# A change to a kernel

A Trainium2 kernel in Tile. Each change is traced through the code before it is run; then its result is given, and at the end why.

## The inputs

From the reference program:

~~~python
D_MODEL = 1024
BATCH = 1
SEQ = 1024
DEPTH = 2
PLE_DIM = 256
N_EVEN = (DEPTH + 1) // 2
N_ODD = DEPTH // 2
SSD_HEADS = 16
SSD_HEAD_DIM = 64
SSD_INNER = SSD_HEADS * SSD_HEAD_DIM
SSD_GROUPS = 2
SSD_HPG = SSD_HEADS // SSD_GROUPS
SSD_STATE = 128
SSD_CONV = 4
SSD_CHUNK = 128
SSD_XBC = SSD_INNER + 2 * SSD_GROUPS * SSD_STATE
SC_DIM = 1024
SC_CONV = 3
MIX_IN = SSD_INNER + SSD_XBC + SSD_HEADS + 3 * SC_DIM
MIX_OUT = SSD_INNER + SC_DIM
ATTN_HEADS = 16
ATTN_KV_HEADS = 4
ATTN_GROUP = ATTN_HEADS // ATTN_KV_HEADS
ATTN_HEAD_DIM = 64
WINDOW = 128
ATTN_BLOCK = 128
QKV_DIM = (ATTN_HEADS + 2 * ATTN_KV_HEADS) * ATTN_HEAD_DIM
D_FF = ((8 * D_MODEL + 3 * 256 - 1) // (3 * 256)) * 256
ALPHA = (2 * DEPTH) ** 0.25
BETA = (8 * DEPTH) ** -0.25
LN_EPS = 1e-5
RMS_EPS = 1e-5
kernel_name = 'hybrid_ssd_shortconv_swa_deepnorm'
~~~

The reference program's inputs, by name, type and shape:

~~~text
x: float32 [1, 1024, 1024]
p: float32 [2, 1, 1024, 256]
w_in_mix: float32 [1, 1024, 5648]
ssd_conv_w: float32 [1, 4, 1536]
ssd_conv_b: float32 [1, 1536]
ssd_dt_bias: float32 [1, 16]
ssd_a_log: float32 [1, 16]
ssd_d: float32 [1, 16]
ssd_norm_w: float32 [1, 1024]
sc_conv_w: float32 [1, 3, 1024]
w_out_mix: float32 [1, 2048, 1024]
w_qkv: float32 [1, 1024, 1536]
b_qkv: float32 [1, 1536]
attn_sinks: float32 [1, 16]
w_o: float32 [1, 1024, 1024]
b_o: float32 [1, 1024]
ln_mix_g: float32 [2, 1024]
ln_mix_b: float32 [2, 1024]
w_ffn_gate: float32 [2, 1024, 2816]
w_ffn_up: float32 [2, 1024, 2816]
w_ffn_down: float32 [2, 2816, 1024]
ln_ffn_g: float32 [2, 1024]
ln_ffn_b: float32 [2, 1024]
w_ple: float32 [2, 256, 1024]
w_ple_gate: float32 [2, 1024, 1024]
b_ple_gate: float32 [2, 1024]
~~~

## The kernel

This version passes the check below. Parts that the changes do not touch are left out, as marked.

~~~python
from contextlib import ExitStack
import concourse.bass as bass
import concourse.tile as tile
from concourse import mybir
from concourse._compat import with_exitstack
F32 = mybir.dt.float32
F32R = mybir.dt.float32r
AF = mybir.ActivationFunctionType
ALU = mybir.AluOpType
AX = mybir.AxisListType
PSUM = bass.MemoryType.PSUM
P = 128
NT = 1024
HB = 512
# ... lines 15 to 21 stand in the diff
EPS = 1e-5
NEG = -1.0e30
_VEC = [("conv_w", 48), ("conv_b", 12), ("ssd_d", 8), ("norm_w", 8), ("sc_w", 24), ("b_q", 8), ("b_k", 2), ("b_o", 8),
        ("ln_mix_g", 16), ("ln_mix_b", 16), ("ln_ffn_g", 16), ("ln_ffn_b", 16), ("b_ple", 16)]
VC = {}
_n = 0
for _name, _k in _VEC:
    VC[_name] = _n
    _n += _k
NVEC = _n
# ... lines 32 to 34 left out
def trunk(ctx: ExitStack, tc: tile.TileContext, xT, pT, w_in, w_dt, w_out, w_q, w_k, w_v, w_o, w_gate, w_up, w_down,
          w_pg, w_p, vecs, rows, consts, sel, out, dbg=None):
    nc = tc.nc
    V = nc.vector
    G = nc.gpsimd
    A = nc.scalar
    T = nc.tensor
    cpool = ctx.enter_context(tc.tile_pool(name="cpool", bufs=1))
    xpool = ctx.enter_context(tc.tile_pool(name="xpool", bufs=16))
    wpool = ctx.enter_context(tc.tile_pool(name="wpool", bufs=3))
    spool = ctx.enter_context(tc.tile_pool(name="spool", bufs=2))
    room = {}
    def open_rooms(*names):
        for n in names:
            c = ExitStack()
            kw = {"space": PSUM} if n.startswith("ps") else {"side": "right"}
            room[n] = c, c.enter_context(tc.tile_pool(name="room_" + n, bufs=8 if n == "r" else 1, reuse_waits="tile", **kw))
    def close_rooms(*names):
        for n in names:
            room.pop(n)[0].close()
    def pool(stack, name, bufs=1, side=None):
        return stack.enter_context(tc.tile_pool(name=name, bufs=bufs, side=side, reuse_waits="tile"))
    def bank(tag, name):
        if "ps8" in room:
            return room["ps8"][1].tile([P, HB], F32, tag="ps", name=name, bufs=8)
        return room["ps"][1].tile([P, HB], F32, tag=tag, name=name, bufs={"g": 2, "c": 1, "a": 3, "b": 2}[tag])
    gtags, gcount = ["g", "g", "c"], [0]
    cst = cpool.tile([P, 640], F32, name="cst")
    ident, tri, mask, ones = cst[:, 0:128], cst[:, 128:256], cst[:, 256:512], cst[:, 512:640]
    vec = cpool.tile([P, NVEC], F32, name="vec")
    row = cpool.tile([P, NROW], F32, name="row")
    mean = cpool.tile([P, P], F32, name="mean")
# ... lines 67 to 73 stand in the diff
    def hs(H):
        return slice(H * HB, (H + 1) * HB)
    def f4(pool, name, tag="f"):
        return (pool or room["r"][1]).tile([P, NT], F32, tag=tag, name=name)
    open_rooms("r", "ps")
    def x4(name, pool=None, tag="x"):
        return (pool or xpool).tile([P, 2, HB], F32R, tag=tag, name=name)
    def gps(name="g"):
        gcount[0] += 1
        return bank(gtags[gcount[0] % len(gtags)], name)
    def split(X, src, lo_eng=None):
        A.copy(X[:, 0, :], src)
        (lo_eng or V).tensor_sub(X[:, 1, :], src, X[:, 0, :].bitcast(F32))
    count = [0]
    wpools = [wpool]
    lo_eng = [V, G]
    def unit(ap, parts=1, at=None):
        k = count[0]
        count[0] += 1
        with tc.high_priority() if k >= 5 else ExitStack():
            st = spool.tile([P, KT, P], F32, tag="st", name="st")
            if at is None:
                wpools.append(wpools.pop(0))
            W = (at or wpools[-1]).tile([P, 2, KT, P], F32R, tag="w", name="W")
            for i in range(parts):
                ks = slice(i * KT // parts, (i + 1) * KT // parts)
                nc.sync.dma_start(st[:, ks], ap[:, ks])
                A.copy(W[:, 0, ks], st[:, ks])
                lo_eng[k % len(lo_eng)].tensor_sub(W[:, 1, ks], st[:, ks], W[:, 0, ks].bitcast(F32))
        return W
    def mm3(ps, W, i, X, first, last):
        T.matmul(ps, W[:, 0, i, :], X[:, 0, :], start=first, stop=False)
        T.matmul(ps, W[:, 0, i, :], X[:, 1, :], start=False, stop=False)
        T.matmul(ps, W[:, 1, i, :], X[:, 0, :], start=False, stop=last)
    def col(W, X, H, ps=None):
        ps = ps or gps()
        for i in range(KT):
            mm3(ps, W, i, X[i][H], i == 0, i == KT - 1)
        return ps
    def stt(out, in0, scalar, in1, op0, op1, eng=None):
        return (eng or V).scalar_tensor_tensor(out=out, in0=in0, scalar=scalar, in1=in1, op0=op0, op1=op1)
    def lag_order(n, lag):
        seq = []
        for i in range(n + lag):
            if i < n:
                seq.append((i, 0))
            if i >= lag:
                seq.append((i - lag, 1))
        return seq
    def dump(name, aps):
        if dbg is not None and name in dbg:
            for i, a in enumerate(aps):
                nc.sync.dma_start(dbg[name][i], a)
    class Norm:
        def __init__(self, pool, r, dst, g, b, base, X, new=None, centered=False):
            self.new, self.centered = new, centered
            self.pool, self.r, self.dst, self.g, self.b, self.base, self.X = pool, r, dst, g, b, base, X
# ... lines 131 to 137 stand in the diff
                sq = self.pool.tile([P, HB], F32, tag="lnt", name="lnt", bufs=2)
                A.activation(sq, rm, AF.Square)
                V.tensor_add(self.q[H], self.q[H], sq)
        def add(self, H, m):
            r, h = self.r, hs(H)
            if self.centered:
                return self.square(H, m)
            if m == 0:
                self.s[H] = self.pool.tile([P, HB], F32, tag="lns", name="lns", bufs=2)
            elif m == 1:
                V.tensor_add(self.s[H], r[0][:, h], r[1][:, h])
            elif m <= 3:
                V.tensor_add(self.s[H], self.s[H], r[m][:, h])
            if m == 3:
                sr = self.pool.tile([P, HB], F32R, tag="lnt", name="lnr", bufs=2)
                A.copy(sr, self.s[H])
                pp = bank("b", "lnp")
                T.matmul(pp, mean_r, sr, start=True, stop=True)
                self.piv[H] = pp
                stt(self.s[H], pp, -4.0, self.s[H], ALU.mult, ALU.add)
                for j in range(4):
                    V.tensor_sub(r[j][:, h], r[j][:, h], pp)
                    self.square(H, j)
            elif m > 3:
                V.tensor_sub(r[m][:, h], r[m][:, h], self.piv[H])
                self.square(H, m)
                V.tensor_add(self.s[H], self.s[H], r[m][:, h])
        def finish(self, H):
            r, h, X, dst = self.r, hs(H), self.X, self.dst
            rs = bank("a", "lnw")
            if self.centered:
                T.matmul(rs, mean, self.q[H], start=True, stop=True)
                sd = self.q[H]
                A.activation(sd, rs, AF.Sqrt, bias=eps)
                V.reciprocal(out=rs, in_=sd)
                return self.scale(H, rs)
            dl = bank("a", "lnd")
            T.matmul(dl, mean, self.s[H], start=True, stop=True)
            T.matmul(rs, mean, self.q[H], start=True, stop=True)
            d2 = self.pool.tile([P, HB], F32, tag="lnt", name="lnt", bufs=2)
            A.activation(d2, dl, AF.Square)
            sd = self.q[H]
            V.tensor_tensor(out=sd, in0=rs, in1=d2, op=ALU.subtract)
            A.activation(sd, sd, AF.Sqrt, bias=eps)
            for j in range(KT):
                V.tensor_sub(r[j][:, h], r[j][:, h], dl)
                if j == 3:
                    V.reciprocal(out=rs, in_=sd)
            self.scale(H, rs)
        def scale(self, H, rs):
            r, h, X, dst = self.r, hs(H), self.X, self.dst
            for j in range(KT):
                if dst[j] is None:
                    dst[j] = f4(None, f"r{j}")
                stt(r[j][:, h], r[j][:, h], vcol(self.g, self.base + j), rs, ALU.mult, ALU.mult)
                A.activation(dst[j][:, h], r[j][:, h], AF.Identity, bias=vcol(self.b, self.base + j))
                X[j][H] = self.new(j, H) if self.new else x4(f"x{j}{H}")
                split(X[j][H], dst[j][:, h], G if j % 2 == 0 else V)
    B11, B21, B22, T1, T3, T4, T2 = range(7)
    NPAIR = NFF // 2 - 1
    def ffn_half(w, H, X, sg, hC):
        wg, wu, f = w
        pg = col(wg, X, H)
        with tc.high_priority():
            A.activation(sg, pg, AF.Silu)
        pu = col(wu, X, H)
        with tc.high_priority():
            V.tensor_tensor(out=sg, in0=sg, in1=pu, op=ALU.mult)
            nc.sync.dma_start(hC[H, f], sg)
    def ffn_first(layer, X, tp, norm, extra):
        hC = tc.dram_tile([2, 2, P, HB], F32, name=f"hC{layer}")
        wpools[:] = [wpool]
        w = [(unit(w_gate[layer, 0]), unit(w_up[layer, 0]), 0),
             (unit(w_gate[layer, 1]), unit(w_up[layer, 1], at=extra[0]), 1)]
# ... lines 212 to 216 left out
    def ffn(layer, first, X, r, X2):
        w01, hC, (wq, cq) = first
        hT = tc.dram_tile([7, NPAIR, P, HB], F32, name=f"hT{layer}")
        xs = tc.dram_tile([KT, P, NT], F32, name=f"xs{layer}")
        xc = tc.dram_tile([KT, P, NT], F32, name=f"xc{layer}")
# ... lines 222 to 225 left out
        def two(pl, name, tag="T"):
            return pl.tile([P, 2, 2, HB], F32R, tag=tag, name=name)
# ... lines 228 to 236 left out
        for k in range(4):
# ... lines 238 to 243 left out
            for src, pl, to, eng in ((b, tb, Tb, V), (a, ta, Ta, G)):
# ... lines 245 to 250 left out
                t = two(pl, f"T{k}")
                sv = src.rearrange("p (b n) -> p b n", b=2)
                A.copy(t[:, :, 0, :], sv)
                eng.tensor_sub(t[:, :, 1, :], sv, t[:, :, 0, :].bitcast(F32))
                to.append((t[:, 0], t[:, 1]))
        Bv = {B11: [X[k][0] for k in range(4)], B21: [X[4 + k][0] for k in range(4)], B22: [X[4 + k][1] for k in range(4)],
              T1: [t[0] for t in Ta], T3: [t[1] for t in Ta], T4: [t[0] for t in Tb], T2: [t[1] for t in Tb]}
        def cast_sub(W, src, eng=None):
            A.copy(W[:, 0], src)
            (eng or V).tensor_sub(W[:, 1], src, W[:, 0].bitcast(F32))
        def weights(ap0, ap1):
            with tc.high_priority():
                a = spool.tile([P, KT, P], F32, tag="st", name="st")
                nc.sync.dma_start(a, ap0)
                b = spool.tile([P, KT, P], F32, tag="st", name="st")
                nc.sync.dma_start(b, ap1)
                def w8(name):
                    return wpool.tile([P, 2, KT, P], F32R, tag="w", name=name)
                lo, hi = slice(0, 4), slice(4, 8)
                wA = w8("wA")
# ... lines 271 to 276 left out
                wS = w8("wS")
# ... lines 278 to 280 left out
                wV = w8("wV")
                cast_sub(wV, b)
            return {B11: (wA, 0), B21: (wA, 4), T2: (wS, 0), B22: (wS, 4), T1: (wU, 0), T3: (wV, 0), T4: (wV, 4)}
        def prod(ps, Ws, which, first):
            W, o = Ws[which]
            for k in range(4):
                x = Bv[which][k]
                for j, (l, xl) in enumerate(((0, 0), (0, 1), (1, 0))):
                    T.matmul(ps, W[:, l, o + k, :], x[:, xl, :], start=first and k == 0 and j == 0, stop=k == 3 and j == 2,
                             skip_group_check=True)
        def seven(Ws, kind):
            c1_, c2_ = f4(None, "c1"), f4(None, "c2")
            h0, h1 = slice(0, HB), slice(HB, NT)
            def hp(f, *a, **k):
                with tc.high_priority():
                    f(*a, **k)
            x, y, z = bank("a", "px"), bank("a", "py"), bank("a", "pz")
            prod(x, Ws, B11, True)
            hp(A.copy, c1_[:, h0], x)
            prod(y, Ws, B21, True)
            hp(V.tensor_add, c1_[:, h0], c1_[:, h0], y)
            prod(x, Ws, T2, False)
            hp(A.copy, c1_[:, h1], x)
            prod(z, Ws, T1, True)
            hp(A.copy, c2_[:, h1], z)
            prod(x, Ws, T3, False)
            hp(V.tensor_add, c2_[:, h1], c2_[:, h1], x)
            if kind == "swap":
                prod(x, Ws, T4, False)
                prod(z, Ws, B22, False)
            else:
                prod(z, Ws, B22, False)
            hp(V.tensor_add, c1_[:, h1], c1_[:, h1], z)
            if kind != "swap":
                prod(x, Ws, T4, False)
            return c1_, c2_, x
        def load_t(src):
            t = f4(xpool, "tf", "x").rearrange("p (b n) -> p b n", b=2)
            nc.gpsimd.dma_start(t, src.rearrange("b p n -> p b n"))
            return t
        xsum = wq.tile([P, 2, NT], F32, tag="w", name="xsum")
        def token_steps():
            acc, new = xsum[:, 0], xsum[:, 1]
            nc.gpsimd.dma_start(acc, xs[0])
            for k in range(1, KT):
# ... lines 326 to 331 stand in the diff
                A.copy(acc[:, hs(H)], pm)
# ... lines 333 to 339 stand in the diff
            f = 2 * q + 2
            h0, h1 = slice(0, HB), slice(HB, NT)
            g1, g2, px = seven(weights(w_gate[layer, f], w_gate[layer, f + 1]), "")
            with tc.high_priority():
                A.activation(g1, g1, AF.Silu)
                A.activation(g2[:, h1], g2[:, h1], AF.Silu)
                A.activation(g2[:, h0], px, AF.Silu)
            if q:
# ... lines 348 to 354 stand in the diff
            V.tensor_tensor(out=u1, in0=u1, in1=g1, op=ALU.mult)
            def keep(t, at, n=2):
                nc.sync.dma_start(hT[at:at + n, q].rearrange("b p n -> p b n"), t.rearrange("p (b n) -> p b n", n=HB))
            keep(u2, B21)
            keep(u1[:, h0], B11, 1)
            next(token, None)
            n1, n2 = f4(xpool, "n1", "x"), f4(xpool, "n2", "x")
            V.tensor_sub(n1[:, h0], u1[:, h1], u1[:, h0])
            V.tensor_sub(n1[:, h1], u2[:, h1], u1[:, h1])
            V.tensor_sub(n2[:, h1], u2[:, h1], n1[:, h0])
            V.tensor_sub(n2[:, h0], u2[:, h0], n2[:, h1])
            keep(n1, T1)
            keep(n2, T4)
        c1.close()
        cq.close()
# ... lines 370 to 389 stand in the diff
                A.copy(t[:, :, 0], st)
                V.tensor_sub(t[:, :, 1], st, t[:, :, 0].bitcast(F32))
            return t
# ... lines 393 to 427 stand in the diff
                    st = spool.tile([P, KT, P], F32, tag="st", name="st")
                    for i in range(2):
                        src = w_down[layer, 2 * (q0 + 2 * kp + i) + 2 + j].rearrange("p (m e) c -> p m e c", e=2)[:, :, 0, :]
                        nc.sync.dma_start(st[:, 4 * i:4 * i + 4], src)
                    return w8(st, "wd", kp, (B11, B21)[j])
            raws, s1s = [], []
            def raw_load():
                with tc.high_priority() if ch else ExitStack():
# ... lines 436 to 452 stand in the diff
                if which == T2:
                    s1s.append(xpool.tile([P, 2, 4, P], F32, tag="x", name="s1"))
                    V.tensor_add(s1s[kp], a21, a22)
                    V.tensor_sub(a21, a11, a21)
                    V.tensor_sub(a11, s1s[kp], a11)
                    return a11
                if which == B22:
                    V.tensor_sub(a12, a12, a11)
                return {T1: s1s[kp], T3: a21, B22: a12, T4: a22}[which]
# ... lines 462 to 553 stand in the diff
            for H in range(2):
                pw = bank("a", "pw")
                hi, lo = Wp[m // 4]
                for i in range(2):
                    k = 2 * (m % 4) + i
                    T.matmul(pw, hi[:, k, :], PX[i][H][:, 0, :], start=i == 0, stop=False)
                    T.matmul(pw, hi[:, k, :], PX[i][H][:, 1, :], start=False, stop=False)
# ... lines 561 to 567 stand in the diff
                st = spool.tile([P, KT, P], F32, tag="st", name="st")
                nc.sync.dma_start(st, w_pg[layer, m])
                hi, lo = [xpool.tile([P, KT, P], F32R, tag="x", name=n) for n in ("wh", "wl")]
# ... lines 571 to 584 stand in the diff
            sg = tp.tile([P, HB], F32, tag="ft", name="sgm", bufs=2)
            n = HB // 2 if newX is None and (m, H) == (MT - 1, 1) else HB
            for c in range(0, HB, n):
                rc = r[m][:, H * HB + c:H * HB + c + n]
                for i in range(KT):
                    for j, (l, xl) in enumerate(((0, 0), (0, 1), (1, 0))):
                        T.matmul(ps[:, c:c + n], W[m][l][:, i, :], X[i][H][:, xl, c:c + n], start=i == j == 0,
                                 stop=i == KT - 1 and j == 2)
                with tc.high_priority():
                    A.activation(sg[:, c:c + n], ps[:, c:c + n], AF.Sigmoid, bias=vcol("b_ple", layer * 8 + m))
                    V.tensor_tensor(out=sg[:, c:c + n], in0=sg[:, c:c + n], in1=pw[:, c:c + n], op=ALU.mult)
                    V.tensor_add(rc, rc, sg[:, c:c + n])
                nc.gpsimd.dma_start(spill[m, :, H * HB + c:H * HB + c + n], rc)
            if newX is not None:
                newX[m][H] = x4(f"x{m}{H}")
                split(newX[m][H], r[m][:, hs(H)])
    def ffn_ple(layer, first, X, r, spill, more):
# ... lines 602 to 609 stand in the diff
        lo_eng[:] = [V, G]
        close_rooms("ps8")
        open_rooms(*(["r", "ps"] if more else []))
        return X3
    def residual(ra, m, pl, src):
        ra[m] = f4(pl, f"ra{m}")
        nc.sync.dma_start(ra[m], src)
    def out_proj(Ws, X, r, norm, lag, scale=1.0, then=None):
        W = {}
        for m, H in lag_order(MT, lag):
            if H == 0:
                for i in range(3) if m == 0 else [m + 2] if m + 2 < MT else []:
                    W[i] = unit(Ws(i))
                if then is not None:
                    then(m)
            ps = col(W[m], X, H)
            with tc.high_priority():
                if scale == 1.0:
                    V.tensor_tensor(out=r[m][:, hs(H)], in0=r[m][:, hs(H)], in1=ps, op=ALU.add)
                else:
                    stt(r[m][:, hs(H)], r[m][:, hs(H)], scale, ps, ALU.mult, ALU.add)
            if norm is not None:
                if H == 0:
                    norm.add(0, m)
                elif m >= 2:
                    norm.add(1, m - 2)
                if (m, H) == (MT - 1, 0):
                    norm.finish(0)
        if norm is not None:
            norm.add(1, MT - 2)
            norm.add(1, MT - 1)
    def empty():
        return [[None, None] for _ in range(KT)]
    X = empty()
    xf = [f4(None, f"xf{j}") for j in range(KT)]
    early = []
    for H in range(2):
        for j in range(KT):
            nc.sync.dma_start(xf[j][:, hs(H)], xT[j].rearrange("p a b -> p (a b)")[:, hs(H)])
            if H == 0 and j in (0, 2):
                early.append(unit(w_in[8 + j // 2], 2 - j // 2))
            X[j][H] = x4(f"x{j}{H}")
            split(X[j][H], xf[j][:, hs(H)], V)
        if H == 0:
            nc.sync.dma_start(vec, vecs)
    YS = [None] * 8
    ysc = [None] * 8
    with ExitStack() as mctx:
        tcm = pool(mctx, "tcm")
        def t2(name):
            return tcm.tile([P, HB], F32, tag="t2", name=name, bufs=3)
        sctx = ExitStack()
        prectx = ExitStack()
# ... lines 663 to 666 left out
        V.tensor_scalar_mul(out=cwh, in0=vec[:, VC["conv_w"]:VC["conv_w"] + 60], scalar1=0.5)
# ... lines 668 to 670 left out
        def steps():
# ... lines 672 to 678 left out
            A.copy(Wdt[:, :, 0:16], wst)
            G.tensor_sub(Wdt[:, :, 16:32], wst, Wdt[:, :, 0:16].bitcast(F32))
            sst = f4(prep, "pre").rearrange("p (a b) -> p a b", b=P)
            nc.sync.dma_start(sst[:48], sel)
            A.copy(SEL[:48], sst[:48])
            dtT = [ts.tile([32, HB], F32, name="dtT", tag="h", bufs=3) for _ in range(2)]
# ... lines 685 to 743 left out
        def xbc_tiles(ns, Ws=None):
# ... lines 745 to 747 left out
            for H, n, W, pre, o in [(H, *a) for H in range(2) for a in zip(ns, Ws, pres, os)]:
                ps = col(W, X, H)
                A.copy(pre[:, hs(H)], ps)
                acc = o[:, hs(H)]
# ... lines 752 to 759 left out
        def ssd(g):
# ... lines 761 to 763 left out
            for Q in range(4):
# ... lines 765 to 767 left out
                for ci in range(2):
# ... lines 769 to 771 left out
                    tp = bank("b", "xst")
# ... lines 773 to 781 left out
                    if c < NCH - 1:
                        xw = ts.tile([P, HB], F32, tag="xw", name="xw")
                        V.tensor_tensor(out=xw.rearrange("p (h d) -> p h d", d=64), in0=v, in1=hb(dx), op=ALU.mult)
                        bp2 = bank("b", "bt")
                        T.transpose(bp2[:, 0:P], Bt_[:, cs], ident)
                        Btok = ts.tile([P, P], F32, tag="btok", name="btok", bufs=2)
                        A.copy(Btok, bp2[:, 0:P])
                        sp = bank("b", "st")
                        T.matmul(sp, Btok, xw, start=True, stop=True)
                        hn = ts.tile([P, HB], F32, tag="h", name="h", bufs=3)
                        if hprev is None:
                            A.copy(hn, sp)
                        else:
                            V.tensor_tensor(out=hn.rearrange("p (h d) -> p h d", d=64),
                                            in0=hprev.rearrange("p (h d) -> p h d", d=64), in1=hb(cd), op=ALU.mult)
                            V.tensor_tensor(out=hn, in0=hn, in1=sp, op=ALU.add)
                        hprev = hn
                qs = slice(Q * 256, (Q + 1) * 256)
                for p in range(4):
                    j = 4 * g + p
                    gp = bank("a", "seg")
# ... lines 803 to 806 left out
                    M = ts.tile([P, HB], F32, tag="m", name="m", bufs=3)
                    for k in range(2):
                        for ci in range(2):
                            a = (2 * Q + ci) * 16 + 8 * g + 2 * p + k
                            o = slice(k * 256 + ci * P, k * 256 + (ci + 1) * P)
                            V.tensor_scalar(out=M[:, o], in0=gp[:, o], scalar1=acs[:, a:a + 1], scalar2=0.0,
                                            op0=ALU.subtract, op1=ALU.min)
                    A.activation(M, M, AF.Exp)
                    V.tensor_tensor(out=M.rearrange("p (k q) -> p k q", k=2), in0=M.rearrange("p (k q) -> p k q", k=2),
                                    in1=cbm.rearrange("p c l -> p (c l)").unsqueeze(1).broadcast_to([P, 2, 256]), op=ALU.mult)
                    yd = bank("a", "yd")
# ... lines 818 to 821 left out
                    yo = bank("a", "yo")
                    lo = P if Q == 0 else 0
                    for ci in range(2):
                        if hin[ci] is not None:
# ... lines 826 to 831 left out
                    stt(y, y, vcol("ssd_d", j), yd[:, 0:256], ALU.mult, ALU.add)
                    V.tensor_tensor(out=e2[:, lo:], in0=e2[:, lo:], in1=yo[:, lo:256], op=ALU.mult)
                    V.tensor_add(y[:, lo:], y[:, lo:], e2[:, lo:])
        def group(g):
            if g == 0:
                YS[0:2] = xbc_tiles((0, 1), early)
# ... lines 838 to 843 left out
        lo_eng[:] = [G]
# ... lines 845 to 847 left out
        cctx = ExitStack()
        def centres():
            cp = pool(cctx, "cen", bufs=2, side="right")
            units = [(l, f) for l in range(2) for f in range(NFF)]
            ts_ = {}
            for i in range(len(units) + 1):
                if i < len(units):
                    l, f = units[i]
                    ts_[i] = cp.tile([P, KT, P], F32, tag="c", name="dc")
                    nc.gpsimd.dma_start(ts_[i], w_down[l, f])
                if i >= 1:
# ... lines 859 to 864 stand in the diff
            if j == 2:
                sctx.close()
                ysp = pool(mctx, "ysp", bufs=6)
            Wc, Wh, Wb = unit(w_in[28 + j]), unit(w_in[36 + j]), unit(w_in[20 + j])
            pre = f4(prep, "spre")
            o = f4(bcp[0] if j < 2 else ysp, f"ysc{j}")
            ysc[j] = o
            for H in range(2):
                pc = col(Wc, X, H)
                t = t2("c")
                A.copy(t, pc)
# ... lines 876 to 880 left out
                V.tensor_tensor(out=pre[:, hs(H)], in0=t, in1=ph, op=ALU.mult)
                acc = o[:, hs(H)]
                A.activation(acc, pre[:, hs(H)], AF.Copy, scale=vcol("sc_w", j * 3 + 2))
                for s in (1, 2):
                    lo, hi = max(H * HB, s), (H + 1) * HB
                    stt(o[:, lo:hi], pre[:, lo - s:hi - s], vcol("sc_w", j * 3 + 2 - s), o[:, lo:hi], ALU.mult, ALU.add)
                pb = col(Wb, X, H)
                V.tensor_tensor(out=acc, in0=acc, in1=pb, op=ALU.mult)
# ... lines 889 to 891 left out
        lo_eng[:] = [V, G]
        for _ in cs:
# ... lines 894 to 896 left out
        rctx = ExitStack()
# ... lines 898 to 905 left out
        def rms(g, q):
            for H in range(2):
                vp = bank("b", "rms")
                T.matmul(vp, ones, q[H], start=True, stop=True)
                A.activation(q[H], vp, AF.Sqrt, bias=eps, scale=1.0 / 512.0)
                V.reciprocal(out=q[H], in_=q[H])
                for jj in range(4):
                    m = 4 * g + jj
                    y = YS[m][:, hs(H)]
                    stt(y, y, vcol("norm_w", m), q[H], ALU.mult, ALU.mult)
        for g in range(2):
            q = [tcm.tile([P, HB], F32, tag="rq", name="rq", bufs=2) for _ in range(2)]
            for jj in range(4):
                m = 4 * g + jj
                W = unit(w_in[m])
# ... lines 921 to 925 left out
                for H in range(2):
                    th = t2("zt")
                    A.activation(th, zps[H], AF.Tanh, scale=0.5)
                    stt(th, th, 1.0, zps[H], ALU.add, ALU.mult)
                    y = YS[m][:, hs(H)]
                    stt(y, th, 0.5, y, ALU.mult, ALU.mult)
# ... lines 932 to 953 left out
        for H in range(2):
# ... lines 955 to 957 left out
    X = empty()
    norm = Norm(Tp, ra, r, "ln_mix_g", "ln_mix_b", 0, X)
    out_proj(lambda m: w_out[m, 0], XY, ra, norm, LAG)
    first = ffn_first(0, X, Tp, norm, extra)
# ... lines 962 to 964 left out
    X = ffn_ple(0, first, X, r, xmid, True)
    def attend(m, t, jj, q, kh, kl, vt, o, ta):
# ... lines 967 to 987 left out
        V.tensor_tensor(out=es, in0=sk, in1=nm, op=ALU.subtract)
        V.tensor_scalar_mul(out=nm, in0=nm, scalar1=-1.0)
# ... lines 990 to 994 left out
        V.tensor_tensor(out=den, in0=den, in1=es, op=ALU.add)
        V.reciprocal(out=den, in_=den)
# ... lines 997 to 1000 left out
        for hd in range(2):
            tp = bank("b", "pt")
# ... lines 1003 to 1016 left out
    with ExitStack() as actx:
# ... lines 1018 to 1022 left out
        for t in range(2):
            W = unit(w_k[t])
# ... lines 1025 to 1039 left out
        for b in range(8):
            ps = gps("v")
            H, o = b // 4, (b % 4) * P
            for i in range(KT):
                wv = Wv[i // 4].rearrange("p l (k n) m -> p l k (n m)", n=2)
                xh, xl = X[i][H][:, 0, o:o + P], X[i][H][:, 1, o:o + P]
# ... lines 1046 to 1051 left out
        for m in range(MT):
            t = m // 4
            W = unit(w_q[m])
# ... lines 1055 to 1078 left out
    X = empty()
# ... lines 1080 to 1083 left out
    norm = Norm(Tp, ra, r, "ln_mix_g", "ln_mix_b", 8, X)
    out_proj(lambda m: w_o[m], XO, ra, norm, LAG, then=reload)
    first = ffn_first(1, X, Tp, norm, extra)
# ... lines 1087 to 1150 left out
def build(d, dbg_names=()):
# ... lines 1152 to 1154 left out
    for name in _ARGS:
        arrays[f"in_{name}"] = d[name]
        args.append(nc.dram_tensor(f"in_{name}", d[name].shape, F32, kind="ExternalInput").ap())
    args.append(nc.dram_tensor("out_0_dram", (KT, P, NT), F32, kind="ExternalOutput").ap())
    dbg = {n: nc.dram_tensor("dbg_" + n, (KT, P, NT), F32, kind="ExternalOutput").ap() for n in dbg_names}
# ... lines 1160 to 1169 left out
~~~

## The check

Each version is built for the chip and then run in the instruction-level simulator with its race detector on. The run must end, and the outputs must be finite and agree with the reference within bounds. A version can fail by a data race, a semaphore race, a deadlock, NaN or inf, wrong values, a read of memory that it has not written, or a refusal by the build. The simulator fills memory that was never written with NaN and refuses most reads of bytes that still belong to an earlier tile. Tile gives a tile its slot at its first write; tiles of one tag take their slots in the order in which the code first writes them, while other ready work may be reordered; a deadlock over slots is found when the kernel is built. The race detector takes semaphore waits and drains, with what follows from them, as order. Queue order serves between TensorE's matmuls and transposes, except in the row-tile case below; on another engine it does not order a compute instruction's write after an earlier compute instruction's read, whatever the distance. It also counts as data races, when nothing orders them, two engines on one PSUM bank and 32-partition quadrant, reads included; two matmuls from different row tiles of one tiling mode into one bank and quadrant; and two Pool instructions in which different Q7 cores both read or both write the same 16 partitions, the cores being counted from each operand's start partition. A wait on an engine's compute instruction covers its earlier compute instructions. Most reads of SBUF or PSUM bytes last written under another tensor's name are refused, padding included.

## Change 1, to the kernel above

~~~diff
--- before.py
+++ after.py
@@ -15,7 +15,7 @@
 KT = 8
 MT = 8
 LAG = 4
-PLAG = 6
+PLAG = 4
 NFF = 22
 NCH = 8
 ALPHA = 4.0 ** 0.25
@@ -67,7 +67,7 @@
     mean_r = cpool.tile([P, P], F32R, name="mean_r")
     eps = cpool.tile([P, 1], F32, name="eps")
     V.memset(eps, EPS)
-    cen = vec[:, 0:2 * NFF].rearrange("p (l n) -> p l n", l=2)
+    cen = vec[:, 0:64].rearrange("p (l n) -> p l n", l=2)
     def vcol(name, i):
         c = VC[name] + i
         return vec[:, c:c + 1]
@@ -131,7 +131,7 @@
             self.s, self.piv, self.q = {}, {}, {}
         def square(self, H, m):
             rm = self.r[m][:, hs(H)]
-            if m == 0:
+            if H not in self.q:
                 self.q[H] = self.pool.tile([P, HB], F32, tag="lnq", name="lnq", bufs=2)
                 A.activation(self.q[H], rm, AF.Square)
             else:
@@ -326,6 +326,7 @@
                 nc.gpsimd.dma_start(new, xs[k])
                 yield
                 G.tensor_add(acc, acc, new)
+            yield
             for H in range(2):
                 pm = bank("a", "xm")
                 T.matmul(pm, mean, acc[:, hs(H)], start=True, stop=True)
@@ -333,7 +334,7 @@
             for k in range(KT):
                 nc.gpsimd.dma_start(new, xs[k])
                 yield
-                V.tensor_sub(new, new, acc)
+                G.tensor_sub(new, new, acc)
                 nc.gpsimd.dma_start(xc[k], new)
         token = token_steps()
         for q in range(NPAIR):
@@ -348,7 +349,8 @@
                 next(token, None)
             u1, u2, px = seven(weights(w_up[layer, f], w_up[layer, f + 1]), "")
             if q == NPAIR - 1:
-                early = [[load_t(hT[w, i:i + 2]) for i in (0, 2)] for w in (B11, B21)]
+                hh = [load_t(hC[H]) for H in range(2)]
+                early = [load_t(hT[B11, i:i + 2]) for i in (0, 2)]
             with tc.high_priority():
                 V.tensor_tensor(out=u2[:, h0], in0=g2[:, h0], in1=px, op=ALU.mult)
             V.tensor_tensor(out=u2[:, h1], in0=u2[:, h1], in1=g2[:, h1], op=ALU.mult)
@@ -370,20 +372,19 @@
         close_rooms("r")
         c2 = ExitStack()
         fe = pool(c2, "fe")
-        wraw = pool(c2, "wraw", bufs=4)
+        wraw = pool(c2, "wraw", bufs=6)
         ft = pool(c2, "ft")
         lnp = pool(c2, "lnp", side="right")
-        chunks = [(0, 4), (4, 4), (8, 2)]
+        chunks = [(0, 6), (6, 4)]
         rr = [f4(ft if m == KT - 1 else xpool, f"rr{m}", "rl" if m == KT - 1 else "x") for m in range(KT)]
-        def residuals(ms, rx):
-            for m in ms:
-                t = rx.pop(0)
-                stt(rr[m], t, ALPHA, rr[m], ALU.mult, ALU.add)
-        turn = [0]
-        def t8(name):
-            i = turn[0] % 6
-            turn[0] += 1
-            return (fe if i < 2 else ft).tile([P, 2, 2, HB], F32R, tag="t", name=name, bufs=2 if i < 2 else 4)
+        places = [fe, fe, ft, ft]
+        def t8(name, pl=None):
+            if pl is None:
+                pl = places[0]
+                places.append(places.pop(0))
+            return pl.tile([P, 2, 2, HB], F32R, tag="t", name=name, bufs=2)
+        def wr(name, dtype=F32R):
+            return wraw.tile([P, 2, KT, P], dtype, tag="wr", name=name)
         def split_t(st):
             t = t8("tt")
             with tc.high_priority():
@@ -393,35 +394,58 @@
         x8 = {}
         def new(j, H):
             if j % 2 == 0:
-                x8[H] = wraw.tile([P, 2, 2, HB], F32R, tag="wr", name=f"x{j}{H}") if H == 1 and j >= 4 else t8(f"x{j}{H}")
+                if (j >= 4) == (H == 0):
+                    x8[H] = t8(f"x{j}{H}", (ft, fe)[H])
+                else:
+                    x8[H] = wr(f"x{j}{H}").rearrange("p a (b c) m -> p (a b c m)", b=2).rearrange("p (k l n) -> p k l n", k=2, l=2)
             return x8[H][:, j % 2]
         norm = Norm(lnp, rr, rr, "ln_ffn_g", "ln_ffn_b", 8 * layer, X2, new, True)
         touched = set()
-        def add(m, H, ps):
+        def add(m, H, ps, last=False):
             o = rr[m][:, hs(H)]
             with tc.high_priority():
                 if (m, H) in touched:
                     V.tensor_tensor(out=o, in0=o, in1=ps, op=ALU.add)
                 else:
                     A.copy(o, ps)
+                if last:
+                    norm.add(H, m)
             touched.add((m, H))
+        def centred(W, src, c):
+            A.activation(W[0], src, AF.Identity, bias=c)
+            stt(W[1], src, c, W[0].bitcast(F32), ALU.add, ALU.subtract)
+        Wd = []
+        for i in range(2):
+            with tc.high_priority():
+                st = spool.tile([P, KT, P], F32, tag="st", name="st")
+                nc.sync.dma_start(st, w_down[layer, i])
+                W = wpool.tile([P, 2, KT, P], F32R, tag="w", name="W")
+                centred((W[:, 0], W[:, 1]), st, cen[:, layer, i:i + 1])
+            Wd.append(W)
+        hh = [split_t(t) for t in hh]
+        for H in range(2):
+            for m in range(MT):
+                ps = bank("a", "dn")
+                for i in range(2):
+                    mm3(ps, Wd[i], m, hh[H][:, i], i == 0, i == 1)
+                add(m, H, ps)
+        reads = {B11: (0, 0), B21: (0, 0), T2: (0, 1), T1: (1, 1), T3: (1, 1), B22: (0, 1), T4: (1, 0)}
         for ch, (q0, n) in enumerate(chunks):
+            end = ch == len(chunks) - 1
             kps = range(n // 2)
-            def w8(src, name, kp, which, src_centred=False):
+            def w8(src, name, kp, which):
                 W = wpool.tile([P, 2, KT, P], F32R, tag="w", name=name)
                 w = W.rearrange("p l (k m) c -> p l k m c", k=2)
                 if len(src.shape) == 3:
                     src = src.rearrange("p (k m) c -> p k m c", k=2)
-                if src_centred:
+                if which in (T3, B22):
                     A.copy(w[:, 0], src)
                     V.tensor_sub(w[:, 1], src, w[:, 0].bitcast(F32))
                     return W
                 for i in range(2):
                     f = 2 * (q0 + 2 * kp + i) + 2
-                    c = f if which == B11 else f + 1
-                    c = cen[:, layer, c:c + 1]
-                    A.activation(w[:, 0, i], src[:, i], AF.Identity, bias=c)
-                    stt(w[:, 1, i], src[:, i], c, w[:, 0, i].bitcast(F32), ALU.add, ALU.subtract)
+                    c = NFF + f // 2 - 1 if which == T1 else f if which == B11 else f + 1
+                    centred((w[:, 0, i], w[:, 1, i]), src[:, i], cen[:, layer, c:c + 1])
                 return W
             def direct(kp, j):
                 with tc.high_priority():
@@ -436,17 +460,11 @@
                     v = {}
                     for j in (0, 1) if ch else (1, 0):
                         for kp in kps:
-                            t = wraw.tile([P, 2, KT, P], F32, tag="wr", name="wr")
+                            t = wr("wr", F32)
                             for i in range(2):
                                 (nc.sync if ch else nc.gpsimd).dma_start(t[:, i], w_down[layer, 2 * (q0 + 2 * kp + i) + 2 + j])
                             v[kp, j] = t.rearrange("p k (m e) c -> p k m e c", e=2)
                     raws.extend([(v[kp, 0], v[kp, 1]) for kp in kps])
-            def centre_raws(kp):
-                for j in range(2):
-                    for i in range(2):
-                        f = 2 * (q0 + 2 * kp + i) + 2 + j
-                        t = raws[kp][j][:, i]
-                        A.activation(t, t, AF.Identity, bias=cen[:, layer, f:f + 1])
             def left(kp, which):
                 a, b = raws[kp]
                 a11, a21, a12, a22 = a[:, :, :, 0, :], a[:, :, :, 1, :], b[:, :, :, 0, :], b[:, :, :, 1, :]
@@ -462,92 +480,76 @@
             xb, yb = [bank("a", f"dx{p}") for p in range(4)], None
             raw_load()
             rx = []
-            for step, which in enumerate((B11, B21, T2, T1, T3, B22, T4)):
-                into_x = step % 2 == 0
-                if step in (1, 3):
+            if end:
+                PX = ple_inputs(layer, wr)
+            for step, which in enumerate((B11, B21, T2, T3, T4, T1, B22) if end else (B11, B21, T2, T1, T3, B22, T4)):
+                fresh = which in (B11, B21, T1)
+                if which in (B21, T1):
                     yb = [bank("a", f"dy{p}") for p in range(4)]
-                bs = xb if into_x else yb
-                fresh = step in (0, 1, 3)
+                bs = yb if which in (B21, T1, B22) else xb
+                if end and which == T1:
+                    places[:] = [fe, fe]
+                    Wp = ple_weights(layer)
                 for kp in kps:
-                    if step == 0 or step == 1 and ch:
+                    if which == B11 or which == B21 and ch:
                         W = direct(kp, step)
-                    elif step == 1:
+                    elif which == B21:
                         with tc.high_priority():
                             W = w8(raws[kp][step][:, :, :, 0, :], "wd", kp, which)
                     else:
                         with tc.high_priority():
-                            W = w8(left(kp, which), "wd", kp, which, True)
+                            W = w8(left(kp, which), "wd", kp, which)
                     q = q0 + 2 * kp
-                    if step == 1:
-                        centre_raws(kp)
-                    tt = split_t(early[step][kp] if ch == 0 and step < 2 else load_t(hT[which, q:q + 2]))
-                    for i in range(2):
-                        kk = 2 * kp + i
-                        t = tt[:, i]
-                        for p in range(4):
+                    tt = split_t(early.pop(0) if early else load_t(hT[which, q:q + 2]))
+                    for p in range(4):
+                        for i in range(2):
+                            kk = 2 * kp + i
                             for j, (l, xl) in enumerate(((0, 0), (0, 1), (1, 0))):
-                                T.matmul(bs[p], W[:, l, 4 * i + p, :], t[:, xl, :], start=fresh and kk == 0 and j == 0,
+                                T.matmul(bs[p], W[:, l, 4 * i + p, :], tt[:, i, xl, :], start=fresh and kk == 0 and j == 0,
                                          stop=kk == n - 1 and j == 2, skip_group_check=True)
-                if ch == 1:
-                    residuals([[], [0], [1], [2], [3], [4, 5], [6, 7]][step], rx)
+                if ch == 0:
+                    for t, m in rx:
+                        stt(rr[m], t, ALPHA, rr[m], ALU.mult, ALU.add)
+                    rx = []
                     for m in [[0], [1], [2], [3], [4, 5], [6, 7], []][step]:
-                        rx.append(f4(xpool, "rx", "x"))
-                        nc.gpsimd.dma_start(rx[-1], xc[m])
+                        rx.append((f4(xpool, "rx", "x"), m))
+                        nc.gpsimd.dma_start(rx[-1][0], xc[m])
+                e, H = reads[which]
                 for p in range(4):
-                    for m, H in {B11: [(0, 0)], B21: [(0, 0)], T2: [(0, 1)], T1: [(1, 1)], T3: [(1, 1)], B22: [(0, 1)], T4: [(1, 0)]}[which]:
-                        add(2 * p + m, H, bs[p])
-        loaded = ple_load(layer, wraw, t8)
-        hh = [split_t(load_t(hC[H])) for H in range(2)]
+                    add(2 * p + e, H, bs[p], end and which in (B21, T4, T1, B22))
+                if end and which == T4:
+                    norm.finish(0)
         lo_eng[:] = [V]
-        Wd = []
-        for i in range(2):
-            with tc.high_priority():
-                st = spool.tile([P, KT, P], F32, tag="st", name="st")
-                nc.sync.dma_start(st, w_down[layer, i])
-                W = wpool.tile([P, 2, KT, P], F32R, tag="w", name="W")
-                c = cen[:, layer, i:i + 1]
-                A.activation(W[:, 0], st, AF.Identity, bias=c)
-                stt(W[:, 1], st, c, W[:, 0].bitcast(F32), ALU.add, ALU.subtract)
-            Wd.append(W)
-        for H in range(2):
-            for m in range(MT):
-                ps = bank("a", "dn")
-                for i in range(2):
-                    mm3(ps, Wd[i], m, hh[H][:, i], i == 0, i == 1)
-                add(m, H, ps)
-                with tc.high_priority() if H == 0 else ExitStack():
-                    norm.add(H, m)
-            if H == 0:
-                ple_products(layer, *loaded, range(4))
-                norm.finish(0)
-                ple_products(layer, *loaded, range(4, MT))
-                wpools[:] = [wpool] * 3 + [As(wraw, "wr")] * 2
-        return rr, c2, lnp, norm
+        wpools[:] = [wpool]
+        ple_products(layer, PX, Wp, range(MT))
+        return rr, c2, lnp, norm, As(wraw, "wr")
     class As:
         def __init__(self, pool, tag):
             self.pool, self.tag = pool, tag
         def tile(self, shape, dtype, tag, name):
             return self.pool.tile(shape, dtype, tag=self.tag, name=name)
     pws = tc.dram_tile([2, KT, 2, P, HB], F32, name="pws")
-    def ple_load(layer, wraw, t8):
+    def ple_inputs(layer, wr):
         PX = []
         for kt in range(2):
             st = spool.tile([P, KT, P], F32, tag="st", name="st")
             nc.sync.dma_start(st, pT[layer, kt])
+            t = wr(f"p{kt}").rearrange("p l (h a) b -> p l h (a b)", h=2)
             sv = st.rearrange("p (h a) b -> p h (a b)", h=2)
-            t = wraw.tile([P, 2, 2, HB], F32R, tag="wr", name=f"p{kt}")
-            A.copy(t[:, :, 0], sv)
-            G.tensor_sub(t[:, :, 1], sv, t[:, :, 0].bitcast(F32))
-            PX.append((t[:, 0], t[:, 1]))
+            A.copy(t[:, 0], sv)
+            G.tensor_sub(t[:, 1], sv, t[:, 0].bitcast(F32))
+            PX.append((t[:, :, 0], t[:, :, 1]))
+        return PX
+    def ple_weights(layer):
         Wp = []
         for i in range(2):
             st = spool.tile([P, KT, P], F32, tag="st", name="st")
             nc.sync.dma_start(st, w_p[layer, i])
-            t = t8(f"wp{i}").rearrange("p a b n -> p a (b n)").rearrange("p a (k m) -> p a k m", m=P)
-            A.copy(t[:, 0], st)
-            G.tensor_sub(t[:, 1], st, t[:, 0].bitcast(F32))
-            Wp.append((t[:, 0], t[:, 1]))
-        return PX, Wp
+            t = [xpool.tile([P, KT, P], F32R, tag="x", name=f"wp{i}") for _ in range(2)]
+            A.copy(t[0], st)
+            G.tensor_sub(t[1], st, t[0].bitcast(F32))
+            Wp.append(t)
+        return Wp
     def ple_products(layer, PX, Wp, ms):
         for m in ms:
             t = f4(xpool, "pwt", "x")
@@ -561,7 +563,7 @@
                     T.matmul(pw, lo[:, k, :], PX[i][H][:, 0, :], start=False, stop=i == 1)
                 A.copy(t[:, hs(H)], pw)
             nc.gpsimd.dma_start(pws[layer, m].rearrange("h p n -> p h n"), t.rearrange("p (h n) -> p h n", h=2))
-    def ple(layer, r, X, tp, norm, newX, spill):
+    def ple(layer, r, X, tp, norm, newX, spill, more):
         W = {}
         def pieces(m):
             with tc.high_priority():
@@ -571,14 +573,19 @@
                 A.copy(hi, st)
                 V.tensor_sub(lo, st, hi.bitcast(F32))
             return hi, lo
-        for m in range(4):
-            W[m] = pieces(m)
+        def weight(m):
+            if m in (3, 4):
+                W[m] = pieces(m)
+            else:
+                w = unit(w_pg[layer, m], at=more if m in (5, 6) else None)
+                W[m] = w[:, 0], w[:, 1]
+        for m in range(6):
+            weight(m)
         for m, H in lag_order(MT, PLAG):
             if H == 0 and m == 2:
                 norm.finish(1)
-            if H == 0 and m >= 4:
-                w = unit(w_pg[layer, m])
-                W[m] = w[:, 0], w[:, 1]
+            if H == 0 and 5 <= m < MT - 1:
+                weight(m + 1)
             pw = tp.tile([P, HB], F32, tag="pw", name="pwt", bufs=2)
             nc.gpsimd.dma_start(pw, pws[layer, m, H])
             ps = bank("a", "pg")
@@ -602,8 +609,8 @@
         X2, X3 = empty(), empty() if more else None
         close_rooms("ps")
         open_rooms("ps8")
-        rr, c2, lnp, norm = ffn(layer, first, X, r, X2)
-        ple(layer, rr, X2, lnp, norm, X3, spill)
+        rr, c2, lnp, norm, more_w = ffn(layer, first, X, r, X2)
+        ple(layer, rr, X2, lnp, norm, X3, spill, more_w)
         dump(f"x3_{layer}", rr)
         c2.close()
         wpools[:] = [wpool]
@@ -859,6 +866,8 @@
                     l, f = units[i - 1]
                     t = ts_.pop(i - 1)
                     A.activation(t, t, AF.Identity, scale=-1.0 / 1024.0, accum_out=cen[:, l, f:f + 1])
+                    if f % 2 and f > 1:
+                        V.tensor_add(cen[:, l, NFF + f // 2 - 1:NFF + f // 2], cen[:, l, f - 1:f], cen[:, l, f:f + 1])
                     yield
         cs = centres()
         for j in range(8):
~~~

### Trace

1. Hunks in order.
- `PLAG` 6 to 4: order of `lag_order(MT, PLAG)` in `ple`.
- `cen` widens to `vec[:, 0:64]`, 32 columns a layer.
- `Norm.square` opens `q[H]` on the first call for H.
- `token_steps`: one more `yield`; the centring subtract moves to `G`.
- Last FFN trip: `hh` (2 loads) and `early` (2 loads), tag "x".
- `wraw` 4 to 6 slots; chunks `(0,6),(6,4)`; `t8` rotates `fe, fe, ft, ft`, 2 slots each; `wr`.
- `new`, `add(last)`, `centred`; the `Wd` products move ahead of the chunks.
- `w8` centres by `which`; `centre_raws` goes.
- Chunk loop: new step order at the end, residuals in chunk 0, norm inside.
- `ple_inputs`, `ple_weights`, `weight` in `ple`; `more_w` passed on.
- `centres` writes pair sums into `cen`.

2. Does `cen` overwrite live constants? `vec` offsets: conv_w 0..47, conv_b 48..59, ssd_d 60..67, norm_w from 68. Layer 0 writes columns 0..21 and sums at `NFF + f // 2 - 1`: f=3 gives 22, f=21 gives 31. Layer 1 sits at 32..63. Its unit f=17 writes 32+29=61, f=15 writes 60, f=21 writes 63. Columns 0..59 are copied by `V.tensor_scalar_mul(out=cwh, ...+ 60)`. Columns 60..63 are `vcol("ssd_d", j)` for j=0..3, read in `stt(y, y, vcol("ssd_d", j), ...)` with `j = 4 * g + p`, so by `ssd(0)` only. The result depends on whether `ssd(0)` is traced before unit 37 (layer 1, f=15). `cs = centres()` stands after the `group` definition and left-out lines 845 to 847; `if j == 2: sctx.close()` lies inside the j loop, and `f4(bcp[0] if j < 2 ...)` uses pools of the SSD part from j=0. The calls of `ssd` and the stepping of `cs` are left out. The printed lines put the SSD context's end at j=2, while the remainder of `cs` is drained by `for _ in cs:` after the loop. Both the read and the write are traced accesses to `vec`, so Tile orders them as traced; no printed line places unit 37 before group 0.

3. Centring of the Strassen weights. Write c0=cen[f], c1=cen[f+1]; a11, a21 take c0 and a12, a22 take c1... checked against `left`: `a11, a21` come from `a` (j=0, unit f), `a12, a22` from `b` (unit f+1). But `s1 = a21 + a22` needs c0+c1. T2 = s1−a11 needs c1; T3 = a11−a21 needs 0; B22 = a12−T2 needs c1−c1 = 0; T4 = a22 needs c1; B21 uses a12, c1; B11 c0. The code: `which in (T3, B22)` uncentred; T1 uses `NFF + f // 2 - 1`; B11 `f`; the rest `f + 1`. For f=2 the T1 index is 22, written at unit f=3 as cen[2]+cen[3]. For f=20 it is 31, written at f=21 as cen[20]+cen[21]. All seven agree.

4. End order B11, B21, T2, T3, T4, T1, B22. Banks: x = B11, +T2, +T3, +T4; y = B21, then fresh T1, +B22. Reads: (0,1) gets x(B11+T2) and y(T1+B22); (1,1) gets x(B11+T2+T3) and y(T1), read before B22 accumulates; (1,0) gets x after T4. These are the same sums as in the first order. `left` mutation: B22 needs a11 after T2, T3 needs a21 after T2; both hold. B11 and B21 stand at steps 0 and 1 in both orders, so `direct(kp, step)` gets the right step. PSUM: xb 4 + yb 4 = 8; the second yb follows the B21 reads. `norm.finish(0)` takes `rs` after T4, when xb is released; then yb 4 + rs + `pw` fit in 8.

5. Last contributions. H=0: even m close at B21, odd m at T4; H=1: odd at T1, even at B22. The `last` set is exactly these. Residuals: loads at steps 0..5 of chunk 0, applied at steps 1..6, all 8; `rr[m]` is fully written by the `Wd` loop before that. `s1s[kp]` is indexed per chunk, as `raws, s1s = [], []` is inside it. `square` opens H=1 at m=1 through `H not in self.q`.

6. Tag "x", 16 slots of 4 KiB. At the last FFN trip: hh 2, early 2, n1, n2, the same 4 early tiles as before. Then rr 7 + early 2 = 9. Chunk 0: rr 7, s1 3, rx at most 2 pending, load 1: 13. Chunk 1 at T1: rr 7, s1 2, Wp 4 = 13, three left for loads. `ple`: rr 7, pieces 4 (Wp released after the products), newX for m=0..3 at H=0: 15. Order: (0..3,0),(4,0),(0,1),(5,0),(1,1),(6,0),(2,1),(7,0),(3,1)... newX[4][0] makes 16. (0,1) needs newX[0][1]. Does rr[0] release? `newX` is allocated, then `split` reads `r[m]`: the write needs a slot while rr[0] is still being read. Live at that point: rr0..6 (7), W3, W4 pieces (4, held until (3,1), (4,1)), newX[0..4][0] (5) = 16. newX[0][1] is the 17th.

7. Can a slot free regardless? `x4` tiles of tag "x" are first written in code order, but the matmuls are not bound to them. Matmuls of (3,1) need W3, X2[·][1], a bank, and not newX. Its `sg` tile ("ft", 2 slots) releases after `V.tensor_add(rc, rc, sg)` and its `pw` tile after the multiply before it; neither needs an "x" slot. Weights 6 and 7: `weight(6)` in `more`, `weight(7)` in `wpool` after W0's (0,1) matmuls. The `st` tiles come from `spool`. So (3,1) can run ahead as other ready work, freeing 2 slots; newX[0][1] frees rr0, and the chain unwinds: each H=1 split frees an rr. Final count is 16 newX with rr7 in `ft`; newX[7][1] is last, all rr0..6 and pieces gone: 16. The shortage of step 6 is a stall, not a cycle.

8. `wraw`, 6 slots of 8 KiB. Chunk 0: 6 raws. Chunk 1: 4 raws, PX 2 = 6. `new` for H=0: j=0,2 take `wr`, j=4,6 take `ft`. `wr` x00 needs a slot: a-raws (j=0) have last reads at T3, b-raws at B22. Two a-raws free after T3, enough for x00, x20. H=1 j=4,6 take the b-raw slots or PX slots; W5, W6 the other two: x00, x20, W5, W6, x41, x61 = 6. W5 is traced first, after b-raws free; W6 likewise; x41, x61 after PX. `fe` serves T1/B22 splits, then x01, x21; `ft` holds x40, x60. No cycle.

9. Space: `wraw` +16 KiB, `ft` tag "t" 4 to 2 slots, −16 KiB. Net zero.

10. `ple_inputs`: t is [p,l,h,512]; `t[:, :, 0]` gives [p,l,512], indexed `[:, 0, :]` hi and `[:, 1, :]` lo. Correct. Token steps: 7+1+8 = 16 yields, 17 calls to finish; calls are 10+9 = 19. `G.tensor_add` and `G.tensor_sub` use SBUF operands starting at partition 0. `wpool`: W0..2 fill 3, W7 follows W0.

11. No certain fault follows from the printed lines. Possible ones, ranked: ssd_d columns 60..63 overwritten early (wrong values, order unseen); the tight "x" count refused as a deadlock. The riskiest new access is `V.tensor_add(cen[...])` into columns 60..63, bounded by `sctx.close()` at j=2 and the late unit index. The forecast is a pass.

Verdict before the run: it passes the check (chance of passing: 62 in 100).

### Result

The version passed the check.

## Why change 1 passed

A near version deadlocked:

~~~text
DeadlockException: Deadlock detected!
Tile st_10717 (needed by I-10719, InstDMACopy from kernel.py::100) is waiting for a slot of tag 'st' (without tag= or offset=, a tile's tag is its name) of pool 'spool' (bufs=2); all of that tag's slots are held by st_10565, st_10641.
Tile x01_10562 (needed by I-10563, InstTensorCopy from kernel.py::85) is waiting for a slot of tag 'x' of pool 'xpool' (bufs=16); all of that tag's slots are held by rr0_8538, rr1_8539, rr2_8540, rr3_8541, rr4_8542, rr5_8543, rr6_8544, wh_10305, wh_10311, wl_10306, wl_10312, x00_10347, x10_10382, x20_10457, x30_10492, x40_10527.
[cut]
~~~

From that version to this one:

~~~diff
--- before.py
+++ after.py
@@ -523,5 +523,5 @@
         wpools[:] = [wpool]
         ple_products(layer, PX, Wp, range(MT))
-        return rr, c2, lnp, norm
+        return rr, c2, lnp, norm, As(wraw, "wr")
     class As:
         def __init__(self, pool, tag):
@@ -564,5 +564,5 @@
                 A.copy(t[:, hs(H)], pw)
             nc.gpsimd.dma_start(pws[layer, m].rearrange("h p n -> p h n"), t.rearrange("p (h n) -> p h n", h=2))
-    def ple(layer, r, X, tp, norm, newX, spill):
+    def ple(layer, r, X, tp, norm, newX, spill, more):
         W = {}
         def pieces(m):
@@ -575,16 +575,16 @@
             return hi, lo
         def weight(m):
-            if 3 <= m < 7:
+            if m in (3, 4):
                 W[m] = pieces(m)
             else:
-                w = unit(w_pg[layer, m])
+                w = unit(w_pg[layer, m], at=more if m in (5, 6) else None)
                 W[m] = w[:, 0], w[:, 1]
-        for m in range(5):
+        for m in range(6):
             weight(m)
         for m, H in lag_order(MT, PLAG):
             if H == 0 and m == 2:
                 norm.finish(1)
-            if H == 0 and m >= 5:
-                weight(m)
+            if H == 0 and 5 <= m < MT - 1:
+                weight(m + 1)
             pw = tp.tile([P, HB], F32, tag="pw", name="pwt", bufs=2)
             nc.gpsimd.dma_start(pw, pws[layer, m, H])
@@ -610,6 +610,6 @@
         close_rooms("ps")
         open_rooms("ps8")
-        rr, c2, lnp, norm = ffn(layer, first, X, r, X2)
-        ple(layer, rr, X2, lnp, norm, X3, spill)
+        rr, c2, lnp, norm, more_w = ffn(layer, first, X, r, X2)
+        ple(layer, rr, X2, lnp, norm, X3, spill, more_w)
         dump(f"x3_{layer}", rr)
         c2.close()
~~~

The tightest place is tag "x" (16 slots) in `ple` of layer 0. At (0,1) the holders are rr0..6 (7), the pieces of weights 3 and 4 (4) and x00..x40 (5), so x01 waits in both versions. The message lists these 16.

By the check's rule, tiles of one tag are first written in code order. In the near version `if 3 <= m < 7:` put the pieces of weights 5 and 6 in "x" behind x01, so the matmuls of (5,0) needed x01. A slot frees only after (3,1), whose matmuls come later in code order. In `ps8` every bank is a tile of tag "ps", so the first matmuls of the groups come in code order. Both `st` slots are held, likely by the loads of weights 5 and 6, so a third `st` waits. The full cycle is cut from the message.

Here `if m in (3, 4):` and `at=more if m in (5, 6) else None` place those weights in `wraw`, returned as `As(wraw, "wr")`. Weight 7 takes a `wpool` slot after the matmuls of (0,1). No matmul up to (3,1) needs an "x" tile first written after x40, so weight 3's pieces free and x01 proceeds. The chip is not run.

The trace in hindsight. Steps 6 to 8 decided it: the count of 16 matches the message's holders, and weights 5 to 7 lie outside "x".

Step 7, "(3,1) can run ahead as other ready work", is false: it follows (5,0), (6,0) and (7,0), and is reached because those need no "x" slot. "each H=1 split frees an rr" is false for m=7: rr7 is in `ft`, so 7 of 8 do.

Step 8, "a-raws (j=0) have last reads at T3", is false: `V.tensor_sub(a12, a12, a11)` reads a11, which lies in the a-raws, at B22. So no raw frees after T3, and x00 and x20 wait for B22, whose work needs neither of them. Its order is wrong as well: `norm.finish(1)` at m = 2 writes x41 and x61 before `weight(6)` at m = 5, so W6 is the last of the six. The count of 6 and "No cycle" still hold.

Step 2 rested on left-out lines (the `ssd` calls, the stepping of `cs`). The pass settles that doubt for the simulator, as it does the slot-count doubt. Step 11 ranked `cen` first; the near run shows the slot cycle was the live risk.

To carry over. When a change moves tiles between pool tags or shortens a loop lag, count the tag's holders at its fullest point. Then check that no matmul up to the one that frees a slot needs a tile of that tag written later in code order.
